# A change to a kernel

A Trainium2 kernel in raw Bass. Each change is traced through the code before it is run; then its result is given, and at the end why.

## The inputs

From the reference program:

~~~python
D_MODEL = 1024
BATCH = 1
SEQ = 256
DEPTH = 2
PLE_DIM = 256
HEAD_DIM = 64
SB_WIDTH = D_MODEL // 4
SB_HEADS = SB_WIDTH // HEAD_DIM
MLA_WIDTH = D_MODEL // 2
MLA_HEADS = MLA_WIDTH // HEAD_DIM
MLA_NOPE_DIM = 64
MLA_ROPE_DIM = 32
MLA_V_DIM = HEAD_DIM
MLA_Q_RANK = 384
MLA_KV_RANK = 256
CONV_WIDTH = D_MODEL // 4
CONV_K = 3
MIX_WIDTH = SB_WIDTH + MLA_WIDTH + CONV_WIDTH
IN_SIZES = (SB_WIDTH, SB_WIDTH, SB_WIDTH,
            MLA_Q_RANK, MLA_KV_RANK, MLA_ROPE_DIM,
            CONV_WIDTH, CONV_WIDTH, CONV_WIDTH)
IN_WIDTH = sum(IN_SIZES)
D_FF = 2816
Q_BLOCK = 128
ROPE_BASE = 10000.0
EPS = 1e-6
NEG_INF = -1e30
GRID_W = 64
CTX_LEN = 256
N_MIXERS = 4
ROPE_THETA = 10000.0
NORM_EPS = 1e-6
NEG_INF_2 = -1e30
DA_HEADS = D_MODEL // (2 * HEAD_DIM)
DA_V_DIM = 2 * HEAD_DIM
SWA_HEADS = D_MODEL // HEAD_DIM
SWA_KV_HEADS = 4
SWA_WINDOW = 128
GA_HEADS = D_MODEL // HEAD_DIM
GA_KV_HEADS = 4
NA_HEADS = D_MODEL // HEAD_DIM
NA_ROWS = 8
NA_COLS = 16
N_GROUPS = 4
def setup_inputs(seed=0):
    out = dict(first_inputs(seed))
    for name, value in second_inputs(seed + 1).items():
        if name != "x":
            out[name + "_2"] = value
    return out
def setup_inputs(seed=0):
    import zlib
    import numpy as np
    out = dict(_drawn_inputs(seed))
    spreads = {}
    factors = {'g_mla_q': 6.288,
     'g_mla_kv': 4.125,
     'g_ffn2_post': 2.867,
     'g_ple_pre': 3.799,
     'mod_b_2': 4.044,
     'norm1_g_2': 8.0,
     'norm2_g_2': 8.0,
     'a_lam_2': 5.555,
     'a_subln_g_2': 8.0,
     'b_sink_2': 8.0,
     'moe_router_g_b_2': 8.0,
     'moe_router_e_b_2': 8.0,
     'final_g_2': 2.887}
    for name, (base, spread) in spreads.items():
        noise = np.random.default_rng([zlib.crc32(name.encode()), seed]).standard_normal(out[name].shape)
        drawn = base * np.exp(spread * noise) if base else spread * noise
        out[name] = jnp.asarray(drawn.astype(out[name].dtype))
    for name, factor in factors.items():
        out[name] = (out[name] * factor).astype(out[name].dtype)
    return out
~~~

## The kernel

This version passes the check below. Parts that the changes do not touch are left out, as marked.

~~~python
from contextlib import ExitStack
import numpy as np
import concourse.bass as bass
from concourse import mybir
F32 = mybir.dt.float32
I32 = mybir.dt.int32
ALU = mybir.AluOpType
ACT = mybir.ActivationFunctionType
AX = mybir.AxisListType.X
ENG = mybir.EngineType
P = 128
D = 1024
KT = D // P
S = 256
# ... lines 15 to 32 left out
    def up(self, *what):
        self.count[1] += self.each
        self.table[(self.name,) + what] = self.count[1]
        return self.sem, self.each
    def at(self, *what):
        return self.sem, self.known[(self.name,) + what] if self.known else 1
# ... lines 39 to 41 left out
    def last(self):
        return self.sem, self.n
# ... lines 44 to 46 left out
    "pe_project": "pr_tile pr_rot kv_block", "pe_values": "v_tile", "pe_attend": "sc_done tw_turned av_done", "pe_out": "o_turned out_tile",
# ... lines 48 to 114 left out
    at, where = 0, {}
# ... lines 116 to 121 left out
class Kernel:
# ... lines 123 to 130 left out
        self.ps = stack.enter_context(nc.psum_tensor("ps", [P, 8, BANK], F32))
# ... lines 132 to 151 left out
    def first_memory(self):
# ... lines 153 to 207 left out
        tmp = [t[:, 0, 0:P] for t in (self.cvb, self.cvc, self.cvh)]
# ... lines 209 to 221 left out
        at = self.offset
# ... lines 223 to 251 left out
        self.h2 = self.take(KT, 2 * S)
        self.Q, self.K, self.V = (self.take(KT, 2 * S) for _ in range(3))
# ... lines 254 to 258 left out
        self.pr2 = self.take(2, 2 * BANK)
        self.at = self.take(2, 4 * P)
# ... lines 261 to 282 left out
        at = (i * DEPTH + l) * KT
        return self.cols[:, at:at + KT]
    def gain_mla(self, l):
        at = P
        return self.cols[:, at + l * 3:at + l * 3 + 3], self.cols[:, at + 6 + l * 2:at + 6 + l * 2 + 2]
    def conv_w(self, l, i, j):
        at = P + 10 + (l * 3 + i) * 2 + j
        return self.cols[:, at:at + 1]
    def mod_col(self, l, which, k, s):
        at = l * 48 + which * 8 + k
# ... lines 293 to 302 left out
def act_setup(k):
    act, s, a = k.nc.scalar, k.s, k.a
    for i, (dst, parts) in enumerate(k.rows):
        r0 = 0
        for v in parts:
            act.dma_start(dst[r0:r0 + v.shape[0], :], v).then_inc(*s[f"rows{i}"].up())
# ... lines 309 to 336 left out
def pe_setup(k):
# ... lines 338 to 340 left out
    for i, (src, parts) in enumerate(k.rows):
        n = sum(v.shape[0] for v in parts)
        pe.wait_ge(s[f"rows{i}"].sem, 16 * len(parts))
        pe.transpose(k.ps[:, 4 + i, 0:n], src[0:n, :], k.c["ident"][0:n, 0:n]).then_inc(*s["cols_turned"].up(i))
# ... lines 345 to 353 left out
    V, s = k.nc.vector, k.s
# ... lines 355 to 367 left out
    V, s = k.nc.vector, k.s
# ... lines 369 to 372 left out
    V, s = k.nc.vector, k.s
# ... lines 374 to 381 left out
    V, s = k.nc.vector, k.s
# ... lines 383 to 390 left out
    V, s, t, R = k.nc.vector, k.s, k.rope_t, slice(0, P)
# ... lines 392 to 439 left out
        last = pe.matmul(k.ps[:, 0, 0:S], k.c["ones"], k.sq[:, t, :], start=(t == 0), stop=(t == 7))
    last.then_inc(*s["post_summed"].up(l, name))
def dve_post_norm(k, l, name, y, gain):
    V, s, r = k.nc.vector, k.s, k.rscale[:, 0:S]
# ... lines 444 to 463 left out
def act_prepare(k, l, name, gain, x_ready):
    act, s = k.nc.scalar, k.s
    for t in range(KT):
        act.wait_ge(*x_ready[t])
        act.activation(k.hu[:, t, :], k.X1[:, t, :], ACT.Copy, scale=gain[:, t:t + 1]).then_inc(*s["made"].up(l, name, t))
# ... lines 469 to 507 left out
    V, s, r = k.nc.vector, k.s, k.rscale[:, S:2 * S]
# ... lines 509 to 574 left out
def sp_latent_part(k, l, i):
    sp, s, a = k.nc.sync, k.s, k.a
    uq, ukv = (a[n].rearrange("l (k p) (h w) -> p (l k) h w", p=P, h=8) for n in ("w_mla_uq", "w_mla_ukv"))
    if i == 0:
        sp.wait_ge(*(s["mx_product"].at(l - 1, "y") if l else s["setup_turned"].at("ctx", 3)))
    w, n, at, width = ((uq, 3, 0, 64), (uq, 3, 64, 32), (ukv, 2, 0, 64), (ukv, 2, 64, 64))[i]
    dst = (k.uq, k.uq_turned, k.uk, k.uv)[i].rearrange("p t (h w) -> p t h w", h=8)
# ... lines 582 to 584 left out
def pe_ffn(k, l, f):
    pe, s, ps = k.nc.tensor, k.s, k.ps
# ... lines 587 to 589 left out
    def product(c, j):
        bank = chunk_bank(c, GU_BANK[j])
# ... lines 592 to 598 left out
        for t in range(HK):
            if c == 0 and j == "P1":
                pe.wait_ge(*s["made"].at(l, name, t))
# ... lines 602 to 611 left out
    def chunk(c):
# ... lines 613 to 633 left out
        if (l, f) == (0, 0) and 1 <= c <= 4:
            if c > 1:
                pe.wait_ge(*(s["setup_out_dve"] if c % 2 == 0 else s["setup_out_act"]).at("ctx", c - 2))
# ... lines 637 to 639 left out
        if mod is not None:
            if (l, f) == (0, 0):
                pe.wait_ge(*s["setup_out_act"].at("ctx", 3))
# ... lines 643 to 702 left out
        last = pe.matmul(k.ps[:, MOD_BANK, n:n + 1], k.sq[:, 0, n * P:(n + 1) * P], k.c["ones"][:, 0:1], start=True, stop=True, skip_group_check=True)
# ... lines 704 to 716 left out
def pe_modulate(k, l, m, slot, bank):
# ... lines 718 to 720 left out
    for t in (0, 2, 4, 6, 1, 3, 5, 7):
        g = t // 2
        last = pe.matmul(k.ps[32 * g:32 * g + 32, bank, :], k.cs[:, t, :], k.mslots[slot][:, t, :], start=(t % 2 == 0), stop=(t % 2 == 1),
                         tile_position=(0, 32 * g), skip_group_check=True)
# ... lines 725 to 729 left out
        last = pe.matmul(k.ps[:, bank, at + 2 * q:at + 2 * q + 2], row[:, q * P:(q + 1) * P], k.c["sel"], start=True, stop=True, skip_group_check=True)
    last.then_inc(*s["mod_turned"].up(l, m))
def dve_modulation_out(k, l, m, bank, at):
    V, s = k.nc.vector, k.s
# ... lines 734 to 737 left out
def act_ffn(k, l, f, gain, x_ready):
    act, s, ps = k.nc.scalar, k.s, k.ps
# ... lines 740 to 752 left out
    for t in range(KT):
        act.wait_ge(*x_ready[t])
        act.activation(k.hu[:, t, :], k.X1[:, t, :], ACT.Copy, scale=gain[:, t:t + 1]).then_inc(*s["made"].up(l, name, t))
# ... lines 756 to 812 left out
    V, s = k.nc.vector, k.s
# ... lines 814 to 818 left out
    V, s = k.nc.vector, k.s
# ... lines 820 to 827 left out
    V, s = k.nc.vector, k.s
# ... lines 829 to 850 left out
def dve_token_sums(k, l, f):
    V, s = k.nc.vector, k.s
    name, t_sum, hu = f"ffn{f}", s["t_sum"], k.hu
    T1, T2, T3, T4 = k.xt
    for t in (0, 2):
        V.wait_ge(*s["made"].at(l, name, t + 1))
        V.tensor_tensor(T1[:, t:t + 2, :], hu[:, t:t + 2, P:S], hu[:, t:t + 2, 0:P], ALU.subtract).then_inc(*t_sum.up(l, f, 1))
    V.wait_ge(*s["made"].at(l, name, KT - 1))
# ... lines 859 to 864 left out
    V, s, sq = k.nc.vector, k.s, k.sq
# ... lines 866 to 870 left out
def dve_ffn(k, l, f):
    V, s, ps = k.nc.vector, k.s, k.ps
# ... lines 873 to 887 left out
    def chunk(c):
# ... lines 889 to 937 left out
    for c in range(CHUNKS):
        chunk(c)
# ... lines 940 to 944 left out
    last = CHUNKS - 1
# ... lines 946 to 962 left out
    for n in (1, 0):
# ... lines 964 to 966 left out
        V.tensor_scalar(k.diag[:, n, :], k.c["ident"], k.rpost[:, n:n + 1], None, ALU.mult).then_inc(*s["y_diag"].up(l, f, n))
# ... lines 968 to 976 left out
    half, n = HALF_OF[name], IN_AT[name][1]
# ... lines 978 to 981 left out
    bank = SCORE_BANKS[g]
# ... lines 983 to 990 left out
        at, n = IN_AT[name]
        sp.dma_start(mixer_weight(k, name), win[:, l * KT:(l + 1) * KT, at:at + n]).then_inc(*s[f"arrive{HALF_OF[name]}"].up("in", l, name))
    def load_out(i):
        half = (2, 3, 0, 1)[i]
# ... lines 995 to 1025 left out
def pe_mixer(k, l):
    pe, s, c, ps, h = k.nc.tensor, k.s, k.c, k.ps, k.h
    done, on = s["mx_product"], s["mx_pe"]
    def product(name, j, dst, src):
        w = mixer_weight(k, name)
        for t in range(KT):
            last = pe.matmul(dst, w[:, t, j * P:(j + 1) * P], src[:, t, :], start=(t == 0), stop=(t == KT - 1), skip_group_check=True)
# ... lines 1033 to 1035 left out
    for t in range(KT):
        pe.wait_ge(*s["made"].at(l, "mix", t))
        for bank, name in enumerate(("q", "k")):
# ... lines 1039 to 1047 left out
        last = product("cq", j, k.banks(4, 2, S)[:, j, :], k.hu)
# ... lines 1049 to 1054 left out
    for t in (0, 2, 4, 6, 1, 3, 5, 7):
        r = slice(32 * (t // 2), 32 * (t // 2) + 32)
        last = pe.matmul(ps[r, 7, 0:S], w[:, t, 256:288], h[:, t, :], start=(t % 2 == 0), stop=(t % 2 == 1), tile_position=(0, 32 * (t // 2)), skip_group_check=True)
# ... lines 1058 to 1060 left out
        last = pe.matmul(ps[:, 5, 0:S], c["ones"], k.sq[:, t, :], start=(t == 0), stop=(t == 2), skip_group_check=True)
# ... lines 1062 to 1064 left out
    for hd in range(4):
        r = slice(64 * (hd % 2), 64 * (hd % 2) + 64)
        pe.matmul(ps[:, hd % 2, (hd // 2) * S:(hd // 2 + 1) * S], k.sbk[r, hd // 2, 0:P], k.sbq[r, hd // 2, :], start=True, stop=True, skip_group_check=True)
        last = pe.matmul(ps[:, 2 + hd % 2, (hd // 2) * P:(hd // 2 + 1) * P], k.sbk[r, hd // 2, P:S], k.sbq[r, hd // 2, P:S],
                         start=True, stop=True, skip_group_check=True)
# ... lines 1070 to 1072 left out
        last = pe.matmul(ps[:, 6, 0:S], c["ones"], k.sq[:, 3 + t, :], start=(t == 0), stop=(t == 1), skip_group_check=True)
# ... lines 1074 to 1104 left out
    for i, m in enumerate(("sum4", "rot_sum")):
        last = pe.matmul(ps[ROPE, TURN_BANKS[2], i * S:(i + 1) * S], c[m], k.kr, start=True, stop=True, tile_position=(0, 64), skip_group_check=True)
# ... lines 1107 to 1145 left out
    for hd in range(4):
        o = slice(64 * (hd % 2), 64 * (hd % 2) + 64)
        at = 2 * (hd % 2) + hd // 2
        pe.matmul(ps[o, 3, (hd // 2) * S:(hd // 2 + 1) * S], k.sbv[:, 0, hd * 64:(hd + 1) * 64], az[:, at, 0:S], start=(hd // 2 == 0), stop=False, skip_group_check=True)
        last = pe.matmul(ps[o, 3, (hd // 2) * S + P:(hd // 2 + 1) * S], k.sbv[:, 1, hd * 64:(hd + 1) * 64], az[:, at, S:S + P],
                         start=False, stop=True, skip_group_check=True)
    last.then_inc(*on.up(l, "sb_out"))
    for g in range(6):
        sc, _, _, h0, i = score_group(k, g)
        pe.wait_ge(*s["mx_dve"].at(l, "probs", g))
        for j in range(4):
            v = sc[:, j // 2, (j % 2) * P:(j % 2 + 1) * P] if i == 0 else sc[:, j, :]
            last = pe.transpose(ps[:, SCORE_BANKS[g], j * P:(j + 1) * P], v, c["ident"])
# ... lines 1159 to 1163 left out
    for hd in range(8):
        o = slice(64 * (hd % 2), 64 * (hd % 2) + 64)
        b, col = 2 + hd // 4, (hd // 2 % 2) * S
        pe.matmul(ps[o, b, col:col + S], k.v[:, 0, hd * 64:(hd + 1) * 64], k.pt[:, hd, 0:S], start=(hd // 2 % 2 == 0), stop=False, skip_group_check=True)
        last = pe.matmul(ps[o, b, col + P:col + S], k.v[:, 1, hd * 64:(hd + 1) * 64], k.pt[:, hd, S:S + P], start=False, stop=True, skip_group_check=True)
# ... lines 1169 to 1181 left out
def act_mixer(k, l):
    act, s, ps = k.nc.scalar, k.s, k.ps
    up, on = s["mx_act"], s["mx_pe"]
# ... lines 1185 to 1211 left out
    for dst, banks, name in ((k.qh, Q_BANKS, "qh"), (k.kh, K_BANKS, "kh")):
        act.wait_ge(*on.at(l, name, 1))
        for i in range(2):
            last = act.activation(every_other(dst, 1, i), k.banks(banks[1], 1, S)[64 * i:64 * i + 64, :, :], ACT.Copy)
# ... lines 1216 to 1242 left out
def dve_mixer(k, l):
    V, s, c, ps = k.nc.vector, k.s, k.c, k.ps
    up, on = s["mx_dve"], s["mx_pe"]
# ... lines 1246 to 1270 left out
    for dst, banks, name in ((k.qh, Q_BANKS, "qh"), (k.kh, K_BANKS, "kh")):
        V.wait_ge(*on.at(l, name, 0))
        for i in range(2):
            last = V.tensor_copy(every_other(dst, 0, i), k.banks(banks[0], 1, S)[64 * i:64 * i + 64, :, :])
# ... lines 1275 to 1282 left out
    for i in range(4):
        r = slice(32 * i, 32 * i + 32)
        last = V.tensor_tensor(k.qh[R, :, :].rearrange("p (r i) s -> p r i s", r=2)[:, :, i, :], t1[r, :, :], t2[r, :, :], ALU.add)
# ... lines 1286 to 1372 left out
def sp_query_weights(k, i):
    sp, s = k.nc.sync, k.s
    sp.dma_start(k.qweights[i], columns(k.a["a_w_qkv_2"][0], 512 * i)).then_inc(*s[f"slot{i}"].up("chunk", i))
def pe_ple(k, l):
    pe, s, ps = k.nc.tensor, k.s, k.ps
# ... lines 1378 to 1386 left out
    for t in range(KT):
        pe.wait_ge(*s["made"].at(l, "ple", t))
# ... lines 1389 to 1396 left out
    for t in range(2):
        for i in range(2):
            last = pe.transpose(ps[:, 2, i * S + t * P:i * S + (t + 1) * P], k.pin[:, t, i * P:(i + 1) * P], k.c["ident"])
# ... lines 1400 to 1432 left out
    V, s = k.nc.vector, k.s
# ... lines 1434 to 1470 left out
def act_context_shifts(k):
    act, s = k.nc.scalar, k.s
    for t in range(KT):
        H = k.h2[:, t, S:2 * S]
        act.wait_ge(*s["t_normed"].at("a0", t, 1))
        act.activation(H, H, ACT.Identity, bias=k.mod_col(0, 0, t, 1)).then_inc(*s["t_made"].up("a0", t, 1))
def pe_context_queries(k, tiles):
# ... lines 1478 to 1480 left out
    for j in tiles:
        if j % 4 == 0:
            pe.wait_ge(*s[f"slot{j // 4}"].at("chunk", j // 4))
        if j == 0:
            pe.wait_ge(*s["t_made"].at("a0", KT - 1, 1))
        pe.wait_ge(*free[j])
        for t in range(KT):
            last = pe.matmul(k.ps[:, CONTEXT_BANKS[j], 0:S], k.qweights[j // 4][:, t, j % 4 * P:(j % 4 + 1) * P], k.h2[:, t, S:2 * S],
# ... lines 1489 to 1497 left out
def sp_chunk(k, n, slot, src, *before):
# ... lines 1499 to 1502 left out
    dst = k.slots2[slot][:, 0:width].rearrange("p (a b) -> p a b", a=src.shape[1])
    sp.dma_start(dst, src).then_inc(*s[f"slot{slot}"].up("chunk", n))
def chunk_view(k, slot, width):
    return k.slots2[slot][:, 0:KT * width].rearrange("p (k f) -> p k f", k=KT)
def columns(w, at, n=512):
# ... lines 1508 to 1515 left out
def act_modulated(k, tag, which, l, streams):
# ... lines 1517 to 1521 left out
    for t in range(KT):
        for st in streams:
            H = k.h2[:, t, st * S:(st + 1) * S]
            act.wait_ge(*s["t_normed"].at(tag, t, st))
            act.activation(H, H, ACT.Identity, bias=k.mod_col(l, which, t, st)).then_inc(*s["t_made"].up(tag, t, st))
def dve_modulated(k, tag, which, l, streams):
    V, s = k.nc.vector, k.s
# ... lines 1529 to 1531 left out
        at = l * 48 + which * 8 + 8
# ... lines 1533 to 1538 left out
    for t in range(KT):
        for st in streams:
            c = slice(st * S, (st + 1) * S)
            V.scalar_tensor_tensor(k.h2[:, t, c], k.x[:, t, c], k.lnA[:, st, t:t + 1], r[:, c], ALU.mult, ALU.mult).then_inc(*s["t_normed"].up(tag, t, st))
def pe_project(k, tag, first, slots, ntok, tiles, dup=False, made=None, behind=None):
    pe, s = k.nc.tensor, k.s
    def rotate(j):
        pe.wait_ge(*s["pr_copied"].at(tag, j))
        if j >= 2:
            pe.wait_ge(*s["pr_sin"].at(tag, j - 2))
        elif behind:
            pe.wait_ge(*s["pr_sin"].at(behind, 6 + j))
        pe.matmul(k.ps[:, 4 + j % 2, 0:S], k.c["rotx"], k.pr2[:, j % 2, 0:S], start=True, stop=True, skip_group_check=True).then_inc(*s["pr_rot"].up(tag, j))
    n = tiles * 64 if dup else 512
    for j in range(tiles):
        w = chunk_view(k, slots[j // 4], n) if slots else k.qweights[j // 4]
        if slots and j % 4 == 0:
            pe.wait_ge(*s[f"slot{slots[j // 4]}"].at("chunk", first + j // 4))
        if not slots and j == 1:
            pe.wait_ge(*s["c_out"].at(7))
        if j >= 4:
            pe.wait_ge(*s["pr_out"].at(tag, j - 4))
        elif behind:
            pe.wait_ge(*s["pr_out"].at(behind, 4 + j))
        halves = ((0, 64), (64, 64)) if dup else ((0, P),)
        for o, m in halves:
            c0 = j * 64 if dup else (j % 4) * P
            for t in range(KT):
                if made is not None and j == 0:
                    pe.wait_ge(*made[t])
                last = pe.matmul(k.ps[o:o + m, j % 4, 0:ntok], w[:, t, c0:c0 + m], k.h2[:, t, 0:ntok], start=(t == 0), stop=(t == KT - 1),
                                 tile_position=(0, o), skip_group_check=True)
        last.then_inc(*s["pr_tile"].up(tag, j))
        if j > 0:
            rotate(j - 1)
    rotate(tiles - 1)
def act_project(k, tag, dst, ntok, tiles, behind=None):
    for j in range(tiles):
        act_project_tile(k, tag, dst, ntok, j, behind)
def factor_of(tag):
    return 0.125 if tag == "q0" else 1.0
def act_project_tile(k, tag, dst, ntok, j, behind=None):
    act, s = k.nc.scalar, k.s
    act.wait_ge(*s["pr_tile"].at(tag, j))
    if j >= 2:
        act.wait_ge(*s["pr_out"].at(tag, j - 2))
    elif behind:
        act.wait_ge(*s["pr_out"].at(behind, 6 + j))
    act.activation(k.pr2[:, j % 2, 0:S], k.ps[:, j % 4, 0:S], ACT.Copy).then_inc(*s["pr_copied"].up(tag, j))
    if ntok > S:
        act.activation(dst[:, j, S:2 * S], k.ps[:, j % 4, S:2 * S], ACT.Copy, scale=factor_of(tag)).then_inc(*s["pr_copied"].up(tag, j, "ctx"))
def dve_project(k, tag, dst, ntok, tiles):
    for j in range(tiles):
        dve_project_tile(k, tag, dst, ntok, j)
def dve_project_tile(k, tag, dst, ntok, j):
    V, s, f = k.nc.vector, k.s, factor_of(tag)
    tmp = k.pr2[:, j % 2, 0:S]
    V.wait_ge(*(s["pr_copied"].at(tag, j, "ctx") if ntok > S else s["pr_copied"].at(tag, j)))
    V.scalar_tensor_tensor(dst[:, j, 0:S], k.ps[:, j % 4, 0:S], f, k.c["cosx"], ALU.mult, ALU.mult).then_inc(*s["pr_cos"].up(tag, j))
    V.wait_ge(*s["pr_rot"].at(tag, j))
    V.scalar_tensor_tensor(tmp, k.ps[:, 4 + j % 2, 0:S], f, k.c["sinx"], ALU.mult, ALU.mult).then_inc(*s["pr_sin"].up(tag, j))
# ... lines 1600 to 1605 stand in the diff
    for c in range(0, cols, 512):
        m = min(512, cols - c)
        slot = slots[c // 512]
        w = chunk_view(k, slot, m)
        pe.wait_ge(*s[f"slot{slot}"].at("chunk", first + c // 512))
        for t in range(4):
            if n >= 2:
                pe.wait_ge(*s["v_out_act" if n % 2 else "v_out_dve"].at(tag, n - 2))
            for i in range(KT):
                last = pe.matmul(k.ps[:, 6 + n % 2, 0:m], k.h2[:, i, t * P:(t + 1) * P], w[:, i, :], start=(i == 0), stop=(i == KT - 1), skip_group_check=True)
            last.then_inc(*s["v_tile"].up(tag, n))
            n += 1
def act_values(k, tag, l, cols):
    act, s = k.nc.scalar, k.s
    for n in range(1, cols // min(512, cols) * 4, 2):
        m = min(512, cols)
        act.wait_ge(*s["v_tile"].at(tag, n))
        act.activation(k.vtok[l][:, n % 4, n // 4 * 512:n // 4 * 512 + m], k.ps[:, 6 + n % 2, 0:m], ACT.Copy).then_inc(*s["v_out_act"].up(tag, n))
def dve_values(k, tag, l, cols):
    V, s = k.nc.vector, k.s
    for n in range(0, cols // min(512, cols) * 4, 2):
        m = min(512, cols)
        V.wait_ge(*s["v_tile"].at(tag, n))
# ... lines 1629 to 1633 left out
def kv_part(k, v, m, half):
    at, n = (v * P, P) if v < 4 else ((v - 4) // 2 * S, S)
    return chunk_view(k, (2 if v < 4 else 4) + m, 512)[:, HK * half:HK * half + HK, at:at + n]
def kv_sums(k, v):
    return k.kvS[0 if v < 4 else 1]
def pe_keys_values(k):
    pe, s, ps, h = k.nc.tensor, k.s, k.ps, k.h2
# ... lines 1641 to 1650 left out
    def rotate(v):
        for j, made, bank in ((v, s["pr_copied"].at("k0", v), 4), (v + 4, u.at(v, "21"), 5)):
            pe.wait_ge(*made)
            pe.wait_ge(*(s["pr_sin"].at("k0", j - 1) if v else s["pr_sin"].at("q0", bank + 2)))
            pe.matmul(ps[:, bank, 0:S], k.c["rotx"], k.pr2[:, bank - 4, 0:S], start=True, stop=True, skip_group_check=True).then_inc(*s["pr_rot"].up("k0", j))
    for v in range(KV):
        if v % 4 == 0:
            for n in range(2):
                pe.wait_ge(*s[f"slot{2 + v // 2 + n}"].at("chunk", 2 + v // 2 + n))
        if v == 0:
            pe.wait_ge(*s["pr_out"].at("q0", 4))
# ... lines 1662 to 1665 left out
        if v == 0:
            pe.wait_ge(*s["pr_out"].at("q0", 6))
            pe.wait_ge(*s["kv_tokens"].at(4))
        else:
            pe.wait_ge(*(s["pr_cos"].at("k0", v - 1) if v < 5 else s["v_out_act"].at("v0", v - 5)))
        product(v, "P5")
        pe.wait_ge(*s["kv_sum"].at(v if v < 4 else v - v % 2, 3))
        pe.wait_ge(*(u.at(v - 1, "u2") if v else s["pr_out"].at("q0", 7)))
# ... lines 1674 to 1687 left out
def act_keys_values(k):
    act, s, ps = k.nc.scalar, k.s, k.ps
    for v in range(KV):
# ... lines 1691 to 1696 left out
        if v < 4:
            act.wait_ge(*(s["pr_out"].at("k0", v - 1) if v else s["pr_out"].at("q0", 6)))
            act.activation(k.pr2[:, 0, 0:S], ps[:, kv_bank(v, "P2"), 0:S], ACT.Copy).then_inc(*s["pr_copied"].up("k0", v))
# ... lines 1700 to 1702 left out
def dve_kv_tokens(k, i):
    V, s, up, h = k.nc.vector, k.s, k.s["kv_tokens"], k.h2
    T1, T2, T3, T4 = (k.kvT[:, n, :, :] for n in range(4))
    if i == 1:
        V.wait_ge(*s["t_made"].at("a0", KT - 1, 1))
        V.wait_ge(*s["t_made"].at("a0", HK - 1, 0))
    if i == 4:
        V.wait_ge(*s["t_made"].at("a0", KT - 1, 0))
# ... lines 1711 to 1715 left out
def dve_kv_sum(k, v, i):
    V, w = k.nc.vector, k.s["kv_sum"]
# ... lines 1718 to 1722 left out
    if i == 1:
        for n in range(2):
            slot = (2 if v < 4 else 4) + n
            V.wait_ge(*k.s[f"slot{slot}"].at("chunk", slot))
# ... lines 1727 to 1734 left out
def dve_keys_values(k):
    V, s, ps = k.nc.vector, k.s, k.ps
    block, u, snap = s["kv_block"], s["kv_u"], s["kv_snap"]
    p1, p5, p7 = k.kv_snaps
    def cos(j, src):
        V.tensor_tensor(k.K[:, j, 0:S], src, k.c["cosx"], ALU.mult).then_inc(*s["pr_cos"].up("k0", j))
    def turned(v):
        for j, bank in ((v, 4), (v + 4, 5)):
            tmp = k.pr2[:, bank - 4, 0:S]
            V.wait_ge(*s["pr_rot"].at("k0", j))
            V.tensor_tensor(tmp, ps[:, bank, 0:S], k.c["sinx"], ALU.mult).then_inc(*s["pr_sin"].up("k0", j))
            V.wait_ge(*s["pr_sin"].last())
            V.tensor_tensor(k.K[:, j, 0:S], k.K[:, j, 0:S], tmp, ALU.add).then_inc(*s["pr_out"].up("k0", j))
    for v in range(KV):
        ahead = {0: 1, 1: 2, 2: 3, 3: 4, 5: 6}.get(v)
        at = (v - 4) // 2 * S
        if v < 4:
            to12, to21, to22 = k.K[:, v, S:2 * S], k.pr2[:, 1, 0:S], k.K[:, v + 4, S:2 * S]
# ... lines 1753 to 1773 left out
        if v < 4:
            V.wait_ge(*s["pr_copied"].at("k0", v))
# ... lines 1776 to 1781 left out
        if 1 <= v < 4:
            V.wait_ge(*s["pr_out"].at("k0", v + 3))
        V.tensor_tensor(to21, k.kvu2, ps[:, kv_bank(v, "P4"), 0:S], ALU.add).then_inc(*u.up(v, "21"))
        if v < 4:
            V.wait_ge(*u.last())
            cos(v + 4, k.pr2[:, 1, 0:S])
# ... lines 1788 to 1797 left out
def pe_attend(k, l, items):
    pe, s, ps = k.nc.tensor, k.s, k.ps
    N, maps, behind = len(items), 2 if l else 1, 3 if l else 4
    for n in range(N + behind):
        if n < N:
# ... lines 1803 to 1805 left out
            for m in range(2):
                r = slice(64 * m, 64 * m + 64)
                last = pe.matmul(ps[:, 2 * (n % 2) + m, 0:nk], k.Q[r, q, t * P:(t + 1) * P], k.K[r, kt, k0:k0 + nk], start=True, stop=(l == 0), skip_group_check=True)
            if l:
                for m in range(2):
                    last = pe.matmul(ps[:, 2 * (n % 2) + m, 0:S], k.c["ident"], k.c[f"swa{t}"][:, 0:S], start=False, stop=True, skip_group_check=True)
            last.then_inc(*s["sc_done"].up(l, n))
        i = n - behind
        if i >= 0:
# ... lines 1815 to 1825 left out
            else:
                for j in range(4):
                    for m in range(2):
                        last = pe.matmul(ps[64 * m:64 * m + 64, b, 0:P], k.vtok[1][:, j, kt * 64:(kt + 1) * 64], k.at[:, m, j * P:(j + 1) * P],
                                         start=(j == 0), stop=(j == 3), tile_position=(0, 64 * m), skip_group_check=True)
            last.then_inc(*s["av_done"].up(l, i))
        i = n - 2
        if 0 <= i < N:
            nk = items[i][4]
            pr = probs(k, i, nk)
            for m in range(maps):
# ... lines 1837 to 1841 left out
                for j in range(nk // P):
                    last = pe.transpose(ps[:, b, j * P:(j + 1) * P], pr[:, m, j * P:(j + 1) * P], k.c["ident"])
                last.then_inc(*s["tw_turned"].up(l, i, m))
def dve_attend_a(k, items):
    V, s, ps = k.nc.vector, k.s, k.ps
    N = len(items)
# ... lines 1848 to 1877 left out
def act_attend_a(k, items):
    act, s, ps = k.nc.scalar, k.s, k.ps
    N = len(items)
# ... lines 1881 to 1905 left out
    V, s, ps = k.nc.vector, k.s, k.ps
# ... lines 1907 to 1934 left out
def act_attend_b(k, items):
    act, s, ps = k.nc.scalar, k.s, k.ps
    N, l = len(items), 1
    for n in range(N + 3):
# ... lines 1939 to 1958 left out
        if i >= 0:
            q, t = items[i][0], items[i][1]
            act.wait_ge(*s["av_done"].at(l, i))
            act.activation(k.h2[:, q, t * P:(t + 1) * P], ps[:, 6 + i % 2, 0:P], ACT.Copy).then_inc(*s["av_out_act"].up(l, i))
# ... lines 1963 to 1973 left out
    V, s = k.nc.vector, k.s
# ... lines 1975 to 1982 left out
def pe_attention_a_end(k):
    pe, s = k.nc.tensor, k.s
    for n in range(8):
# ... lines 1986 to 1989 left out
        for j in range(4):
            last = pe.transpose(k.ps[:, n % 4, j * P:(j + 1) * P], rows_of(k)[:, t, (h0 + j) * P:(h0 + j + 1) * P], k.c["ident"])
        last.then_inc(*s["o_turned"].up(n))
class Routing:
# ... lines 1994 to 1998 left out
    def choice_tiles(self):
# ... lines 2000 to 2004 left out
        self.before = self.small(nt, 32)
        self.nb, self.nbb, self.base, self.ibase = self.small(1), self.small(P), self.small(33), self.small(33).bitcast(I32)
# ... lines 2007 to 2026 left out
class Picked(Routing):
    def __init__(self, k, l):
        self.numbers(l)
        V, K = k.Vflat, k.Kflat
        self.V, self.at, self.end = V, 0, 4096
# ... lines 2032 to 2041 left out
        self.shifts = K[:, 0:2048].rearrange("p (s k c) -> p s k c", s=2, k=KT)
        self.scaled = [K[:, at:at + 512] for at in (2048, 2560, 0, 512, 1024, 1536, 1024, 1536)]
        self.root, self.rootT = K[:, 3648:3776], K[:, 3776:3904]
        self.squares = k.at[:, 1, :]
        self.yring = k.at.rearrange("p a b -> p (a b)")
        self.wsh = K[:, 3072:3648].rearrange("p (s k e) -> p s k e", s=2, k=KT)
# ... lines 2048 to 2054 left out
        V = k.Vflat
        self.V, self.at, self.end = V, 1024, 4096
# ... lines 2057 to 2072 left out
        at = k.at.rearrange("p a b -> p (a b)")
# ... lines 2074 to 2094 left out
def sp_expert_part(k, l, e, i):
# ... lines 2096 to 2099 left out
    if i < 2:
        src = w.rearrange("l e (p k) f -> p (l e) (k f)", p=P)[:, e + l * NE, :]
        dst = k.wslots[slot]
    else:
        q = P // BLOCK[l]
        src = w.rearrange("l e (q p j) d -> p (l e q) (j d)", q=q, p=P)[:, (e + l * NE) * q:(e + l * NE + 1) * q, :]
        dst = k.wslots[slot].rearrange("p (q d) -> p q d", q=q)
    sp.dma_start(dst, src).then_inc(*s[f"slot{slot}"].up("expert", l, e))
def sp_experts_rows(k, m, first):
    sp, s, l = k.nc.sync, k.s, m.l
    for p in range(3 * NE):
        if p == 10:
            sp_wait_first_gated(k, m)
        elif p != 11:
            sp.wait_ge(*(first[ROW_SLOTS[p]] if p < 10 else s["moe_ended"].at(l, "expert", (p - 10) // 3)))
        sp_expert_part(k, l, p // 3, p % 3)
# ... lines 2116 to 2133 left out
    pe, s, ps, c, l, nt = k.nc.tensor, k.s, k.ps, k.c, m.l, m.nt
# ... lines 2135 to 2144 left out
    V, r, nt = k.nc.vector, k.s["r_dve"], m.nt
# ... lines 2146 to 2155 left out
def dve_choice(k, m):
    V, s, ps, c, l, nt, BL = k.nc.vector, k.s, k.ps, k.c, m.l, m.nt, m.BL
# ... lines 2158 to 2190 left out
    V.tensor_scalar(m.base, ps[:, b_base, 0:33], float(BL), None, ALU.mult).then_inc(*r.up())
    V.tensor_copy(m.ibase, ps[:, b_base, 0:33]).then_inc(*r.up(l, "based"))
    V.wait_ge(*r.last())
    V.tensor_tensor(m.pos, ps[:, b_ranks, 0:nt * 32].rearrange("p (t e) -> p t e", t=nt), m.base[:, 0:32].unsqueeze(1).broadcast_to([P, nt, 32]), ALU.add).then_inc(*r.up())
# ... lines 2195 to 2201 left out
    V, s, l = k.nc.vector, k.s, m.l
# ... lines 2203 to 2215 left out
    nc, last = k.nc, MAXROWS // m.BL
# ... lines 2217 to 2220 left out
def pe_project_picked(k, m, first, slots, src):
    pe, s, ps = k.nc.tensor, k.s, k.ps
    for j in range(KT):
        slot = slots[j // 4]
        w = chunk_view(k, slot, 512)
        if j % 4 == 0:
            pe.wait_ge(*s[f"slot{slot}"].at("chunk", first + j // 4))
# ... lines 2228 to 2246 left out
    pe, s, ps = k.nc.tensor, k.s, k.ps
# ... lines 2248 to 2250 left out
        for half in range(2):
# ... lines 2252 to 2266 left out
        last = k.nc.tensor.matmul(k.ps[:, 3, 144 + t:145 + t], sq[:, t * P:(t + 1) * P], k.c["ones"][:, 0:1], start=False, stop=stop, skip_group_check=True)
# ... lines 2268 to 2281 left out
        last = pe_turn_piece(k, m, t, i)
# ... lines 2283 to 2286 left out
    return k.nc.tensor.matmul(k.ps[:, HALF_BANKS[t, i // 4], (i % 4) * P:(i % 4 + 1) * P], m.scaled[i][:, t * P:(t + 1) * P], k.c["ident"], start=(i % 4 == 0), stop=False,
                              is_transpose=True, skip_group_check=True)
# ... lines 2289 to 2291 left out
def pe_shift_half(k, m, t, half):
    R = slice(32 * t, 32 * t + 32)
    k.nc.tensor.matmul(k.ps[:, HALF_BANKS[t, half], :], m.rootT[R, :], m.shift_rows[R, t // 2, 512 * half:512 * half + 512], start=False, stop=True,
                       tile_position=(32 * t, 0), skip_group_check=True).then_inc(*k.s["xs_shifted"].up(t, half))
def pe_finish_rows(k, m):
    pe, s = k.nc.tensor, k.s
    pe.wait_ge(*s["xs_root"].at())
    pe.transpose(k.ps[:, 1, 0:P], m.root, k.c["ident"]).then_inc(*s["xs_turned"].up("root"))
# ... lines 2300 to 2303 left out
    for t, half in HALVES[:4]:
# ... lines 2305 to 2307 left out
    for t, half in HALVES[4:]:
# ... lines 2309 to 2311 left out
def act_project_picked(k, m):
    act, s, ps = k.nc.scalar, k.s, k.ps
    for i in range(KT):
# ... lines 2315 to 2322 left out
        for st in range(2):
            c = slice(st * S, (st + 1) * S)
# ... lines 2325 to 2339 left out
    V, s = k.nc.vector, k.s
# ... lines 2341 to 2353 left out
def dve_picked_factors(k, m):
    V, s = k.nc.vector, k.s
# ... lines 2356 to 2359 left out
    for st in range(2):
        shift = k.mod[:, 24:32, st]
        V.tensor_tensor(m.wsh[:, st, :, :], m.wr, shift.unsqueeze(2).broadcast_to([P, KT, 36]), ALU.mult)
        V.tensor_tensor(m.shifts[:, st, :, :], k.c["ident"].unsqueeze(1).broadcast_to([P, KT, P]), shift.unsqueeze(2).broadcast_to([P, KT, P]), ALU.mult).then_inc(*r.up())
# ... lines 2364 to 2373 left out
    for t, half in HALVES:
# ... lines 2375 to 2381 left out
    V, s, ps = k.nc.vector, k.s, k.ps
# ... lines 2383 to 2392 left out
def dve_places(k, m, g, wait=True):
    V = k.nc.vector
# ... lines 2395 to 2402 left out
def pe_pick_rows(k, m):
    for t in range(4):
        for q in range(4):
            last = k.nc.tensor.matmul(k.ps[32 * q:32 * q + 32, 1, 0:256], m.pick[:, t, :], m.rows[:, t, 256 * q:256 * q + 256], start=(t == 0), stop=(t == 3),
                                      tile_position=(0, 32 * q), skip_group_check=True)
    last.then_inc(m.n["x_picked"].sem, 1)
def pe_experts_picked(k, m):
    pe, s, ps, l, BL, W, F = k.nc.tensor, k.s, k.ps, m.l, m.BL, m.W, m.F
# ... lines 2411 to 2416 left out
    for e in range(NE):
# ... lines 2418 to 2422 left out
        with pe.Fori(first_block(k, m, e, ENG.PE), first_block(k, m, e + 1, ENG.PE)) as g:
            pe.wait_ge(*m.step("x_ready", g, 1, 1))
            pe.wait_ge(*m.step("hidden", g, 0, 1))
            for wv, a in ((wg, 0), (wu, F)):
                for t in range(KT):
                    for q in range(4):
                        last = pe.matmul(ps[BL * q:BL * q + BL, 0, a:a + F], m.xeT[:, t, :], wv[:, t, F * q:F * q + F], start=(t == 0), stop=(t == KT - 1),
                                         tile_position=(0, BL * q), skip_group_check=True)
# ... lines 2431 to 2435 left out
            pe.transpose(ps[:, 2, 0:P], m.hb, k.c["ident"]).then_inc(m.n["h_turned"].sem, 1)
# ... lines 2437 to 2441 left out
            for f in range(4):
                for q in range(4):
                    last = pe.matmul(ps[BL * q:BL * q + BL, 3, 0:W], m.hT[:, f, :], wd[:, f, W * q:W * q + W], start=(f == 0), stop=(f == 3),
                                     tile_position=(0, BL * q), skip_group_check=True)
            last.then_inc(m.n["down"].sem, 1)
        pe.matmul(ps[0:32, 0, 511:512], k.c["ident"][:, 0:32], k.c["ident"][:, 0:1], start=True, stop=True, skip_group_check=True).then_inc(*s["moe_ended"].up(l, "expert", e))
def act_experts_picked(k, m):
    act, s, ps, l, BL, W = k.nc.scalar, k.s, k.ps, m.l, m.BL, m.W
# ... lines 2450 to 2464 left out
    V = k.nc.vector
# ... lines 2466 to 2468 left out
    V, s, ps, l, F = k.nc.vector, k.s, k.ps, m.l, m.F
# ... lines 2470 to 2473 left out
    dve_places(k, m, 0, wait=False)
# ... lines 2475 to 2495 left out
def pool_store(k, m, b, which):
    BL, W = m.BL, m.W
# ... lines 2498 to 2521 left out
    V, s, l = k.nc.vector, k.s, m.l
    V.wait_ge(*s["moe_weighed"].at(l, t))
    V.scalar_tensor_tensor(m.g1[:, t, :], m.g2[:, t, :], m.w[:, 1, t:t + 1], m.g1[:, t, :], ALU.mult, ALU.add).then_inc(*s["moe_combined"].up(l, t))
def pe_turn_results(k, m, t, g, bank):
    pe, s, l = k.nc.tensor, k.s, m.l
    pe.wait_ge(*s["moe_combined"].at(l, t))
    for j in range(4):
        last = pe.transpose(k.ps[:, bank, j * P:(j + 1) * P], m.g1[:, t, (4 * g + j) * P:(4 * g + j + 1) * P], k.c["ident"])
    last.then_inc(*s["moe_turned"].up(l, t, g))
def dve_add_results(k, m, t, g, bank):
    V, s, l = k.nc.vector, k.s, m.l
# ... lines 2533 to 2536 left out
        last = V.scalar_tensor_tensor(X, k.ps[:, bank, j * P:(j + 1) * P], k.mod_col(l, 5, i, t // 2), X, ALU.mult, ALU.add)
    last.then_inc(*s["moe_added"].up(l, t, g))
def act_square_part(k, m, t, g):
    act, s, l = k.nc.scalar, k.s, m.l
    act.wait_ge(*s["moe_added"].at(l, t, g))
    act.activation(k.sqb[:, (2 * t + g) % 4, :].rearrange("p (j c) -> p j c", j=4), k.x[:, 4 * g:4 * g + 4, t * P:(t + 1) * P], ACT.Square).then_inc(*s["t_squared"].up("a1", t, g))
def pe_sum_part(k, t, g, bank):
    pe, s = k.nc.tensor, k.s
    pe.wait_ge(*s["t_squared"].at("a1", t, g))
    for j in range(4):
        last = pe.matmul(k.ps[:, bank, 0:P], k.c["ones"], k.sqb[:, (2 * t + g) % 4, j * P:(j + 1) * P], start=(g == 0 and j == 0), stop=(g == 1 and j == 3), skip_group_check=True)
    last.then_inc(*s["t_summed"].up("a1", t, g))
def act_root_part(k, t, bank):
    act, s = k.nc.scalar, k.s
    act.wait_ge(*s["t_summed"].at("a1", t, 1))
    act.activation(k.at[:, 0, t * P:(t + 1) * P], k.ps[:, bank, 0:P], ACT.Sqrt, scale=1.0 / D, bias=k.eps[:, 0:1]).then_inc(*s["t_root"].up("a1", t))
def dve_factor_part(k, t):
    V, s = k.nc.vector, k.s
    r = k.at[:, 0, t * P:(t + 1) * P]
    V.wait_ge(*s["t_root"].at("a1", t))
    V.reciprocal(r, r).then_inc(*s["t_recip"].up("a1", t))
def act_shift_stream(k, t, st):
    act, s = k.nc.scalar, k.s
    H = k.h2[:, t, st * S:(st + 1) * S]
    act.wait_ge(*s["t_normed"].at("a1", t, st))
    act.activation(H, H, ACT.Identity, bias=k.mod_col(1, 0, t, st)).then_inc(*s["t_made"].up("a1", t, st))
def dve_norm_stream(k, t, st):
    V, s = k.nc.vector, k.s
    c = slice(st * S, (st + 1) * S)
    V.scalar_tensor_tensor(k.h2[:, t, c], k.x[:, t, c], k.lnA[:, st, t:t + 1], k.at[:, 0, c], ALU.mult, ALU.mult).then_inc(*s["t_normed"].up("a1", t, st))
def pe_queries_between(k, m):
# ... lines 2568 to 2574 left out
    for j in range(KT):
        w = chunk_view(k, (2, 3)[j // 4], 512)
        if j % 4 == 0:
            pe.wait_ge(*s[f"slot{(2, 3)[j // 4]}"].at("chunk", 8 + j // 4))
        if j >= 4:
            pe.wait_ge(*s["pr_out"].at("q1", j - 4))
        for t in range(KT):
            if j == 0:
                pe.wait_ge(*s["t_made"].at("a1", t, 0))
            last = pe.matmul(k.ps[:, j % 4, 0:S], w[:, t, (j % 4) * P:(j % 4 + 1) * P], k.h2[:, t, 0:S], start=(t == 0), stop=(t == KT - 1), skip_group_check=True)
        last.then_inc(*s["pr_tile"].up("q1", j))
# ... lines 2586 to 2600 left out
def pe_rotate_queries(k, j):
    pe, s = k.nc.tensor, k.s
    pe.wait_ge(*s["pr_copied"].at("q1", j))
    if j >= 2:
        pe.wait_ge(*s["pr_sin"].at("q1", j - 2))
    pe.matmul(k.ps[:, 4 + j % 2, 0:S], k.c["rotx"], k.pr2[:, j % 2, 0:S], start=True, stop=True, skip_group_check=True).then_inc(*s["pr_rot"].up("q1", j))
def act_queries_between(k, m):
# ... lines 2608 to 2621 left out
    for j in range(KT):
        act_project_tile(k, "q1", k.Q, S, j)
# ... lines 2624 to 2636 left out
def dve_queries_between(k, m):
# ... lines 2638 to 2654 left out
    for j in range(KT):
        dve_project_tile(k, "q1", k.Q, S, j)
# ... lines 2657 to 2669 left out
def pe_project_rows(k, m, first, slots, src):
    pe, s, ps = k.nc.tensor, k.s, k.ps
    for j in range(KT):
        slot = slots[j // 4]
        w = chunk_view(k, slot, 512)
        if j % 4 == 0:
            pe.wait_ge(*s[f"slot{slot}"].at("chunk", first + j // 4))
# ... lines 2677 to 2693 left out
def pe_turn_rows(k, i):
    pe, s = k.nc.tensor, k.s
    pe.wait_ge(*s["out_added"].at(1, i))
    for t in range(2):
        last = pe.transpose(k.ps[:, 4 + 2 * t + i // 4, (i % 4) * P:(i % 4 + 1) * P], k.x[:, i, t * P:(t + 1) * P], k.c["ident"])
    last.then_inc(*s["xr_turned"].up(i))
def pe_row_factors(k, m):
# ... lines 2701 to 2705 left out
    for q in range(4):
        last = pe.matmul(ps[32 * q:32 * q + 32, 3, 128:384], k.c["ones"][:, 0:32], m.gates[:, 2 * q:2 * q + 2, :], start=True, stop=True,
                         tile_position=(0, 32 * q), skip_group_check=True)
# ... lines 2709 to 2719 left out
def pe_residual_rows(k):
    pe, s = k.nc.tensor, k.s
    for half in range(2):
        for t in range(2):
            pe.wait_ge(*s["xr_out"].at(t, half))
            pe.matmul(acc_bank(k, t, half), k.c["ident"], token_rows(k, t, 2 * half, 2), start=True, stop=False, skip_group_check=True)
# ... lines 2726 to 2749 left out
def dve_row_factors(k, m):
# ... lines 2751 to 2765 left out
    V.tensor_tensor(m.gates, k.c["ident"].unsqueeze(1).broadcast_to([P, KT, P]), gate.unsqueeze(2).broadcast_to([P, KT, P]), ALU.mult).then_inc(*r.up("factors"))
# ... lines 2767 to 2800 left out
def pe_pick(k, m, bank=1):
    for t in range(2):
        for q in range(4):
            rows = token_rows(k, t, 0, 4).rearrange("p u (r v c) -> p v c u r", v=4, c=2)[:, q, :, :, :]
            last = k.nc.tensor.matmul(k.ps[32 * q:32 * q + 32, bank, 0:256], m.pick[:, t, :], rows, start=(t == 0), stop=(t == 1),
                                      tile_position=(0, 32 * q), skip_group_check=True)
    last.then_inc(m.n["x_picked"].sem, 1)
def pe_turn_picked(k, m):
    for c in range(2):
        last = k.nc.tensor.transpose(k.ps[:, 1, 256 + c * P:256 + (c + 1) * P], m.xe[:, c * P:(c + 1) * P], k.c["ident"])
    last.then_inc(m.n["x_turned"].sem, 1)
def pe_put(k, m, second, stop=False):
    for q in range(4):
        R, t = slice(32 * q, 32 * q + 32), (q + second) % 2
        last = k.nc.tensor.matmul(acc_bank(k, t, q // 2)[:, q % 2, :], m.putT[R, t, :], m.yb[R, :], start=False, stop=stop,
                                  tile_position=(32 * q, 0), skip_group_check=True)
    return last
def pe_experts_rows(k, m):
# ... lines 2819 to 2824 left out
    for e in range(NE):
# ... lines 2826 to 2830 left out
        with pe.Fori(first_block(k, m, e, ENG.PE), first_block(k, m, e + 1, ENG.PE)) as g:
            pe.wait_ge(*m.step("x_ready", g, 2, 2))
            pe.wait_ge(*m.step("hidden", g, 0, 1))
            for wv, a in ((wg, 0), (wu, F)):
                for t in range(KT):
                    for q in range(4):
                        last = pe.matmul(ps[BL * q:BL * q + BL, 0, a:a + F], m.xeT[:, t, :], wv[:, t, F * q:F * q + F], start=(t == 0), stop=(t == KT - 1),
                                         tile_position=(0, BL * q), skip_group_check=True)
# ... lines 2839 to 2847 left out
            for t in range(2):
                last = pe.transpose(ps[:, 3, 256 + t * P:256 + (t + 1) * P], m.put[:, t, :], k.c["ident"])
# ... lines 2850 to 2854 left out
            pe.transpose(ps[:, 2, 0:P], m.hb, k.c["ident"]).then_inc(m.n["h_turned"].sem, 1)
# ... lines 2856 to 2858 left out
            for f in range(4):
                for q in range(4):
                    last = pe.matmul(ps[BL * q:BL * q + BL, 3, 0:W], m.hT[:, f, :], wd[:, f, W * q:W * q + W], start=(f == 0), stop=(f == 3),
                                     tile_position=(0, BL * q), skip_group_check=True)
            last.then_inc(m.n["down"].sem, 1)
        pe.matmul(ps[0:32, 0, 511:512], k.c["ident"][:, 0:32], k.c["ident"][:, 0:1], start=True, stop=True, skip_group_check=True).then_inc(*s["moe_ended"].up(l, "expert", e))
# ... lines 2865 to 2971 left out
def sp_program(k, ms, out):
# ... lines 2973 to 2988 left out
    sp_experts(k, ms[0], {2: s["kv_block"].at(3, "P2"), 3: s["kv_block"].at(3, "P4"), 4: s["kv_block"].at(KV - 1, "P2"), 5: s["kv_block"].at(KV - 1, "P4"),
                          0: s["out_tile"].at(0, 3), 1: s["out_tile"].at(0, 7), 6: s["xs_shifted"].at(*HALVES[-1]), 7: s["xs_shifted"].at(*HALVES[-1]), 9: s["out_tile"].at(0, 7)})
    w = a["b_w_qkv_2"][0]
    sp_chunk(k, 8, 2, columns(w, 0), s["moe_ended"].at(0, "expert", 30))
    sp_chunk(k, 9, 3, columns(w, 512))
    sp_chunk(k, 10, 4, columns(w, D, S))
    sp_chunk(k, 11, 5, columns(w, D + S, S), s["gathered1"].at(0, 1))
    w = a["b_w_o_2"][0]
    sp_chunk(k, 12, 0, columns(w, 0), s["moe_turned"].at(0, 3, 1))
    sp_chunk(k, 13, 1, columns(w, 512))
    sp.dma_start(k.sink, a["b_sink_2"].broadcast_to([P, 16])).then_inc(*s["sink_in"].up())
# ... lines 3000 to 3006 stand in the diff
    pe, s = k.nc.tensor, k.s
    pe_setup(k)
    for l in range(DEPTH):
        pe_ffn(k, l, 0)
        pe_mixer(k, l)
        pe_ffn(k, l, 1)
        pe_ple(k, l)
    pe_context_queries(k, (2, 3, 4, 5))
    for t in range(KT):
        pe_sums(k, "a0", t)
    pe_context_queries(k, (6, 7))
    pe.wait_ge(*s["const2"].at())
    pe_project(k, "q0", 0, None, S, 8, made=[s["t_made"].at("a0", t, 0) for t in range(KT)])
    pe_keys_values(k)
    pe.wait_ge(*s["kv_u"].at(KV - 1, "21"))
    pe.wait_ge(*s["v_out_act"].at("v0", KV - 5))
    pe_attend(k, 0, items_a())
    pe_attention_a_end(k)
    pe.wait_ge(*s["o_out"].at(7))
    pe_project_picked(k, ms[0], 6, (0, 1), k.Q)
# ... lines 3027 to 3035 stand in the diff
    pe.wait_ge(*s["av_out_act"].at(1, 15))
    pe_project_rows(k, ms[1], 12, (0, 1), k.h2)
    pe_residual_rows(k)
    pe_count(k, ms[1])
    pe_experts_rows(k, ms[1])
def act_program(k, ms):
    act, s = k.nc.scalar, k.s
    act_setup(k)
    ready = first_x(k)
    for l in range(DEPTH):
# ... lines 3046 to 3055 left out
    act_context_queries(k, (2, 3, 4, 5))
    act_modulated(k, "a0", 0, 0, (0,))
    act_context_queries(k, (6, 7))
    act_project(k, "q0", k.Q, S, 8)
    act_keys_values(k)
    act_attend_a(k, items_a())
    act_attention_a_end(k)
    router_load(k, act, ms[0])
    act.dma_start(*ms[0].const3).then_inc(*s["const30"].up(0))
    act_project_picked(k, ms[0])
# ... lines 3066 to 3072 stand in the diff
    act_router_rows(k, ms[1])
    act_experts_rows(k, ms[1])
    act_final(k)
def dve_program(k, ms):
    V, s = k.nc.vector, k.s
    dve_setup(k)
    for l in range(DEPTH):
        dve_ffn(k, l, 0)
        dve_mixer(k, l)
        dve_ffn(k, l, 1)
        dve_ple(k, l)
    V.wait_ge(*s["added"].last())
    dve_modulated(k, "a0", 0, 0, (0,))
    V.wait_ge(*s["const2"].at())
    dve_first_queries(k)
    dve_keys_values(k)
    dve_attend_a(k, items_a())
    dve_attention_a_end(k)
    dve_project_picked(k, ms[0])
# ... lines 3092 to 3098 stand in the diff
    dve_project_rows(k, ms[1])
    dve_router_rows(k, ms[1])
    dve_experts_rows(k, ms[1])
    dve_final(k, ms[1])
def pool_program(k, ms):
    pool, s = k.nc.gpsimd, k.s
    pool_setup(k)
    for l in range(DEPTH):
        pool_prepare(k, l, "mix", added_before(k, l, "ffn0"))
        pool_mixer(k, l)
        if l == 1:
# ... lines 3110 to 3140 left out
~~~

## The check

Each version is built for the chip and then run in the instruction-level simulator with its race detector on. The run must end, and the outputs must be finite and agree with the reference within bounds. A version can fail by a data race, a semaphore race, a deadlock, NaN or inf, wrong values, a read of memory that it has not written, or a refusal by the build. The simulator fills memory that was never written with NaN and refuses most reads of bytes that still belong to an earlier tile.

## Change 1, to the kernel above

~~~diff
--- before.py
+++ after.py
@@ -1600,6 +1600,51 @@
     V.wait_ge(*s["pr_cos"].last())
     V.wait_ge(*s["pr_sin"].last())
     V.tensor_tensor(dst[:, j, 0:S], dst[:, j, 0:S], tmp, ALU.add).then_inc(*s["pr_out"].up(tag, j))
+def pe_keys_twice(k):
+    pe, s, ps = k.nc.tensor, k.s, k.ps
+    w = chunk_view(k, 4, S)
+    pe.wait_ge(*s["slot4"].at("chunk", 10))
+    for b in range(2):
+        pe.wait_ge(*s["pr_out"].at("q1", 4 + b))
+        for t in range(KT):
+            if b == 0:
+                pe.wait_ge(*s["t_made"].at("a1", t, 1))
+            last = pe.matmul(ps[:, b, :], w[:, t, b * P:(b + 1) * P], k.h2[:, t, :], start=(t == 0), stop=(t == KT - 1), skip_group_check=True)
+        last.then_inc(*s["pr_tile"].up("k1", b))
+    for j in range(4):
+        base, half = k.pr2[:, j // 2, 0:2 * S], slice(j % 2 * 64, j % 2 * 64 + 64)
+        pe.wait_ge(*s["pr_copied"].at("k1", j // 2))
+        if j < 2:
+            pe.wait_ge(*s["pr_out"].at("q1", 6 + j))
+        else:
+            pe.wait_ge(*s["pr_out"].at("k1", j - 2))
+            pe.wait_ge(*s["pr_copied"].at("k1", j - 2, "ctx"))
+        for o in (0, 64):
+            pe.matmul(ps[o:o + 64, 2 + j % 2, :], k.c["ident"][:, half], base, start=True, stop=True, tile_position=(0, o), skip_group_check=True)
+        for o in (0, 64):
+            last = pe.matmul(ps[o:o + 64, 4 + j % 2, 0:S], k.c["rotx"][:, half], base[:, 0:S], start=True, stop=True, tile_position=(0, o), skip_group_check=True)
+        last.then_inc(*s["pr_rot"].up("k1", j))
+def act_keys_twice(k):
+    act, s, ps = k.nc.scalar, k.s, k.ps
+    for b in range(2):
+        act.wait_ge(*s["pr_tile"].at("k1", b))
+        act.wait_ge(*s["pr_out"].at("q1", 6 + b))
+        act.activation(k.pr2[:, b, 0:2 * S], ps[:, b, :], ACT.Copy).then_inc(*s["pr_copied"].up("k1", b))
+    for j in range(4):
+        act.wait_ge(*s["pr_rot"].at("k1", j))
+        act.activation(k.K[:, j, S:2 * S], ps[:, 2 + j % 2, S:2 * S], ACT.Copy).then_inc(*s["pr_copied"].up("k1", j, "ctx"))
+def dve_keys_twice(k):
+    V, s, ps = k.nc.vector, k.s, k.ps
+    for j in range(4):
+        dst, tmp = k.K[:, j, 0:S], k.pr2[:, j % 2, 2 * S:3 * S]
+        V.wait_ge(*s["pr_rot"].at("k1", j))
+        if j >= 2:
+            V.wait_ge(*s["pr_out"].at("k1", j - 2))
+        V.tensor_tensor(dst, ps[:, 2 + j % 2, 0:S], k.c["cosx"], ALU.mult).then_inc(*s["pr_cos"].up("k1", j))
+        V.tensor_tensor(tmp, ps[:, 4 + j % 2, 0:S], k.c["sinx"], ALU.mult).then_inc(*s["pr_sin"].up("k1", j))
+        V.wait_ge(*s["pr_cos"].last())
+        V.wait_ge(*s["pr_sin"].last())
+        V.tensor_tensor(dst, dst, tmp, ALU.add).then_inc(*s["pr_out"].up("k1", j))
 def pe_values(k, tag, first, slots, cols):
     pe, s = k.nc.tensor, k.s
     n = 0
@@ -3000,7 +3045,7 @@
     router_load(k, sp, ms[1])
     sp.dma_start(*ms[1].const3).then_inc(*s["const31"].up(1))
     done, probs_read = s["sc_done"].at(1, 15), s["tw_turned"].at(1, 15, 1)
-    sp_experts_rows(k, ms[1], {2: s["pr_tile"].at("q1", 3), 3: s["pr_tile"].at("q1", 7), 4: s["pr_tile"].at("k1", 3), 5: s["v_tile"].at("v1", 3),
+    sp_experts_rows(k, ms[1], {2: s["pr_tile"].at("q1", 3), 3: s["pr_tile"].at("q1", 7), 4: s["pr_tile"].at("k1", 1), 5: s["v_tile"].at("v1", 3),
                                7: done, 9: done, 6: probs_read, 0: s["out_tile"].at(1, 3), 1: s["out_tile"].at(1, 7), 8: s["out_tile"].at(1, 7)})
     sp_final(k, out)
 def pe_program(k, ms):
@@ -3027,9 +3072,10 @@
     pe_count(k, ms[0])
     pe_experts_picked(k, ms[0])
     pe_queries_between(k, ms[0])
-    pe_project(k, "k1", 10, (4,), 2 * S, 4, dup=True, made=[s["t_made"].at("a1", t, 1) for t in range(KT)], behind="q1")
+    pe_keys_twice(k)
     pe_values(k, "v1", 11, (5,), S)
     pe.wait_ge(*s["pr_out"].at("k1", 3))
+    pe.wait_ge(*s["pr_copied"].at("k1", 3, "ctx"))
     pe.wait_ge(*s["v_out_dve"].at("v1", 2))
     pe.wait_ge(*s["v_out_act"].at("v1", 3))
     pe_attend(k, 1, items_b())
@@ -3066,7 +3112,7 @@
     act_router_picked(k, ms[0])
     act_experts_picked(k, ms[0])
     act_queries_between(k, ms[0])
-    act_project(k, "k1", k.K, 2 * S, 4, behind="q1")
+    act_keys_twice(k)
     act_values(k, "v1", 1, S)
     act_attend_b(k, items_b())
     act_project_rows(k, ms[1])
@@ -3092,7 +3138,7 @@
     dve_router_picked(k, ms[0])
     dve_experts_picked(k, ms[0])
     dve_queries_between(k, ms[0])
-    dve_project(k, "k1", k.K, 2 * S, 4)
+    dve_keys_twice(k)
     dve_values(k, "v1", 1, S)
     V.wait_ge(*s["sink_in"].at())
     dve_attend_b(k, items_b())
~~~

### Trace

1. Hunk by hunk.
 - First hunk: adds `pe_keys_twice`, `act_keys_twice` and `dve_keys_twice`. They touch banks 0 and 1 (base products), 2 and 3 (duplicated keys) and 4 and 5 (rotated keys), `k.pr2[:, b, 0:512]`, `k.pr2[:, j % 2, 512:768]` and `k.K[:, 0:4, 0:512]`. The semaphores are `pr_tile`, `pr_copied`, `pr_rot`, `pr_cos`, `pr_sin` and `pr_out` under "k1".
 - `sp_program`: slot 4's release moves from `pr_tile` ("k1", 3) to ("k1", 1).
 - `pe_program`: the "k1" call is replaced, and a wait on `pr_copied` ("k1", 3, "ctx") is added before `pe_attend`.
 - `act_program`, `dve_program`: the matching calls are replaced.

2. Shapes. `self.pr2 = self.take(2, 2 * BANK)`, with a bank of 512 fp32, gives 1024 columns per row. The base takes 0:512 and `tmp` takes 512:768, so both fit and do not overlap. `w = chunk_view(k, 4, S)` has 256 columns; b=0 takes 0:128 and b=1 takes 128:256, in range. A product of 512 fp32 fills exactly one bank, which the Trainium skill's PSUM page allows. `k.c["ident"][:, half]` is 128 by 64, and its output is 64 partitions starting at 0 or 64, matching `tile_position=(0, o)`.

3. Values. For j=1, `half` is 64:128 and `base` is row 0. The identity slice copies partitions 64..127, which are weight columns 64..127, the second key head. The old loop used `c0 = j * 64`, the same head. For j=3, row 1 and half 64:128 give columns 192..255. Does `rotx[:, half]` give the same rotation? The Q path applies `rotx` to two 64-wide heads stacked on the partitions, so a per-head operator has one block per head; its column half then rotates the chosen head. The construction of `rotx` is left out; nothing printed contradicts this. The scale for "k1" was 1.0, so plain multiplies match.

4. Accumulation flags. In bank 2 the o=0 matmul with `start=True` clears quadrants 0 and 1, and the o=64 matmul clears quadrants 2 and 3. By the PSUM page the zero region is bank by written quadrants, so neither start damages the other half.

5. PE reuse of banks. b=0 writes bank 0, last used by q1 tile 4; `pr_out` ("q1", 4) follows that tile's cosine read, and the copy precedes it through the rotation. b=1 is likewise covered by tile 5. j=0 writes banks 2 and 4, last used by tile 6, and waits for `pr_out` ("q1", 6). j=1 waits for 7. j=2 rewrites banks 2 and 4 after `pr_out` ("k1", 0) and `pr_copied` ("k1", 0, "ctx"), so both readers are done. j=3 is the same with index 1. The writer side holds.

6. `pr2`. ACT copies base b over `pr2[:, b, 0:512]` after `pr_out` ("q1", 6 + b), the last reader of that row's old temporary. `tmp` for j=2 reuses row 0 after `pr_out` ("k1", 0), the add that reads it. Could the attention's probabilities overwrite a base still being read? They follow `sc_done`, which PE reaches after its own key matmuls and `pr_out` ("k1", 3). Who else might hold columns 512:768 during the preceding expert block lies in left-out lines.

7. Counts and progress. ACT raises `pr_copied` in the order 0, 1, then "ctx" 0..3, one engine, so the increments are ordered. PE does both bases, then j=0 waits for base 0. ACT's base copies need only q1 results. PE j=2 needs ctx 0, which ACT issues after `pr_rot` 0; no circle appears. `pr_tile` has only 0 and 1 now; the release of slot 4 names 1, after both reads of the weights.

8. The two readers of banks 2 and 3. Take j=0. ACT runs `act.wait_ge(*s["pr_rot"].at("k1", j))`, then reads `ps[:, 2 + j % 2, S:2 * S]`, which is bank 2, columns 256:512, all partitions. DVE runs `V.wait_ge(*s["pr_rot"].at("k1", j))`, then reads `ps[:, 2 + j % 2, 0:S]`, which is bank 2, columns 0:256, all partitions. Both are released by the same increment. Does another line order them? For j=0 the DVE has no further wait, and ACT waits on nothing of the DVE's. Its two base copies are already done, since `pr_rot` 0 needs base 0, and base 1 may only delay ACT slightly. At j=2 and j=3 the DVE's extra wait is `pr_out` ("k1", j - 2), its own semaphore, which says nothing of ACT.

9. The replaced code did order this. `dve_project_tile` waited on `s["pr_copied"].at(tag, j, "ctx") if ntok > S`, which ACT raised after reading the second half of the same bank; only then did the cosine product read columns 0:256. The change drops that wait, and `pr_copied` with "ctx" now goes only to PE. Disjoint columns do not excuse it: the Trainium skill's PSUM page states that ScalarE and VectorE on one bank and quadrant collide, reads against reads included, with the readers mostly getting wrong data.

10. Timing of the overlap. At j=0 base 1's copy (512 columns from bank 1) may occupy ACT when `pr_rot` 0 fires, so the ACT read could start after the DVE's. At j=1 to j=3 ACT has nothing else queued but the previous ctx copy. At j=2 PE waits for both `pr_out` 0 and ctx 0, so DVE and ACT are both likely close to idle on arrival, and the two reads begin almost together. The order is missing on every trip; overlap is likely on at least one.

11. Remaining places. The DVE's sine read uses bank 4 or 5, which ACT does not touch. The base copy reads bank 0 or 1, untouched by the DVE at that time. Before `pe_attend`, `pr_out` 3 covers banks 4 and 5 and the DVE's side of 2 and 3, and the new "ctx" 3 wait covers ACT's side. `pe_values` uses banks 6 and 7 as before.

12. Weighing. Arithmetic, slots, counts and reuse close. The one open fault is that ACT and DVE read bank 2 or 3 under the same `pr_rot` release with nothing between them. The forecast is a PSUM bank conflict; the remaining doubt is whether two reads in one bank are reported.

Verdict before the run: it fails with a data race (chance of passing: 14 in 100).

### Result

The version failed with a data race.

~~~text
PsumBankConflict: PSUM bank conflict (core 0): Activation READ(ps) and the earlier DVE READ(ps) both use PSUM bank 2, partitions 0-31, and nothing orders them: the earlier instruction is DVE instruction #2037 and engine Activation is only synchronized with DVE instructions through #2036.
Prior Instruction I-26282 : DVE TensorTensor wait:S[pe_project]>=99 out=[dt.float32@arena_set+39427:[[53200, 128], [1, 256]]] in=[dt.float32@ps_set+1024:[[4096, 128], [1, 256]], dt.float32@arena_set+29513:[[53200, 128], [1, 256]]] op=AluOpType.mult  update:S[dve_project]++1
Current Instruction I-19890 : ACT Activation wait:S[pe_project]>=99 out=[dt.float32@arena_set+39683:[[53200, 128], [1, 256]]] in=[dt.float32@ps_set+1280:[[4096, 128], [1, 256]], 0, 1, 0] func=ActivationFunctionType.Copy  update:S[act_project]++1
~~~

## Trying a fix

Steps 8 and 9 found it. Activation reads `ps_set+1280`, DVE `ps_set+1024`: the two halves of bank 2. Both wait for `S[pe_project]>=99`; Activation knows DVE through #2036, not #2037. Restoring the "ctx" wait before the cosine product supplies the order, for bank 3 too.

~~~diff
--- before.py
+++ after.py
@@ -1639,4 +1639,5 @@
         dst, tmp = k.K[:, j, 0:S], k.pr2[:, j % 2, 2 * S:3 * S]
         V.wait_ge(*s["pr_rot"].at("k1", j))
+        V.wait_ge(*s["pr_copied"].at("k1", j, "ctx"))
         if j >= 2:
             V.wait_ge(*s["pr_out"].at("k1", j - 2))
~~~

DVE now reads bank 2 or 3 only after Activation's copy from it, on all four trips. No circle forms: the "ctx" copy needs only `pr_rot` and the base copies, which need no "k1" result of DVE. No count changes. The remaining risk is a fault hidden behind the first, such as the left-out `rotx` not being block-diagonal or an earlier user of `pr2` columns 256:768; both seem unlikely. Chance of passing: 88 in 100.

The patched version passed the check.

The run confirms the cause and that no circle forms; it was on the simulator, not a chip. The patch cures the fault. It also puts DVE's sine product, which reads bank 4 or 5 and needs no such order, after ACT's copy, because that product is queued behind the cosine product. The forecast's "which need no "k1" result of DVE" fits the base copies, and `pr_rot` only at j=0 and 1: `pr_rot` at j=2 and 3 follows `pr_out` ("k1", j - 2).

## Why change 1 failed

The rule is that of the Trainium skill's PSUM page: two engines must not be in one bank and quadrant at once, whether they read or write. By that page a chip is harmed where the reads overlap: error 1004 and mostly wrong data.

The trace in hindsight. Steps 8 and 9 decided it. Step 9's "now goes only to PE" holds for the printed lines. One sentence of step 8 is false: ACT's "two base copies are already done" does not follow, because for j=0 PE waits for base 0's copy, `pr_copied` ("k1", 0), and not for base 1's, so base 1's copy may still be pending, as step 10 itself says. Step 7's "need only q1 results" leaves out that each base copy also waits for `pr_tile` ("k1", b). Neither slip touches the verdict. The result settles the doubt left in step 12: two reads in one bank are reported. Step 10's guess about which trips overlap was not needed; the check asks whether an order exists. Step 3 rested on the left-out construction of `rotx` and step 6 on left-out users of `pr2`; the patched version keeps both unchanged and passes, so neither was a fault under the check.

To carry over. When a change lets two engines use one PSUM bank in the same 32-partition quadrant, or replaces code that did, check that something orders one engine's access after the other's, reads included; a shared release from the matmul does not order two readers, even of disjoint columns.
